# A change to a kernel

A Trainium2 kernel in Tile for eight cores. Each change is traced through the code before it is run; then its result is given, and at the end why.

## The inputs

From the reference program:

~~~python
D_MODEL = 1024
BATCH = 1
SEQ = 512
DEPTH = 1
HEAD_DIM = 64
DIL_GROUPS = ((128, 1), (512, 4), (2048, 16))
A_HEADS_PER_GROUP = 4
A_HEADS = A_HEADS_PER_GROUP * len(DIL_GROUPS)
A_OUT = A_HEADS_PER_GROUP * HEAD_DIM
B_HEADS = 4
B_V_DIM = 2 * HEAD_DIM
B_OUT = B_HEADS * B_V_DIM
C_HEADS = 4
C_OUT = C_HEADS * HEAD_DIM
IDX_HEADS = 8
IDX_DIM = 64
TOPK_MAX = 256
D_FF = 2816
NUM_BUCKETS = 32
MAX_DISTANCE = 2048
BIAS_HEADS = A_HEADS + B_HEADS + C_HEADS
Q_BLOCK = 128
RMS_EPS = 1e-6
A_QKV_COLS = 3 * A_HEADS * HEAD_DIM
B_QK_COLS = 4 * B_HEADS * HEAD_DIM
B_V_COLS = B_HEADS * B_V_DIM
C_COLS = C_HEADS * HEAD_DIM + 2 * HEAD_DIM
IDX_COLS = IDX_HEADS * IDX_DIM + IDX_DIM + IDX_HEADS
GATE_COLS = 3 * D_MODEL
N_IN = A_QKV_COLS + B_QK_COLS + B_V_COLS + C_COLS + IDX_COLS + GATE_COLS
kernel_name = "hybrid_gated_dilated_diff_dsa_macaron"
_drawn_inputs = setup_float32
def setup_float32(seed: int = 0) -> dict:
    key = jax.random.key(0)
    ks = jax.random.split(key, 20)
    f32 = jnp.float32
    def dense(k, shape, fan_in):
        return jax.random.normal(k, shape, f32) * fan_in ** -0.5
    def gain(k, shape):
        return 1.0 + 0.05 * jax.random.normal(k, shape, f32)
    return {
        "x": jax.random.normal(ks[0], (BATCH, SEQ, D_MODEL), f32),
        "rel_bias": 0.5 * jax.random.normal(ks[1], (NUM_BUCKETS, BIAS_HEADS), f32),
        "ffn1_norm": gain(ks[2], (DEPTH, D_MODEL)),
        "ffn1_w_gate": dense(ks[3], (DEPTH, D_MODEL, D_FF), D_MODEL),
        "ffn1_w_up": dense(ks[4], (DEPTH, D_MODEL, D_FF), D_MODEL),
        "ffn1_w_down": dense(ks[5], (DEPTH, D_FF, D_MODEL), D_FF),
        "mix_norm": gain(ks[6], (DEPTH, D_MODEL)),
        "w_in": dense(ks[7], (DEPTH, D_MODEL, N_IN), D_MODEL),
        "qk_gain": gain(ks[8], (DEPTH, 3, 2, HEAD_DIM)),
        "diff_lambda": 0.1 * jax.random.normal(ks[9], (DEPTH, 4, HEAD_DIM), f32),
        "diff_out_norm": gain(ks[10], (DEPTH, B_V_DIM)),
        "w_branch_a": dense(ks[11], (DEPTH, A_OUT, D_MODEL), A_OUT),
        "w_branch_b": dense(ks[12], (DEPTH, B_OUT, D_MODEL), B_OUT),
        "w_branch_c": dense(ks[13], (DEPTH, C_OUT, D_MODEL), C_OUT),
        "w_out": dense(ks[14], (DEPTH, D_MODEL, D_MODEL), D_MODEL),
        "ffn2_norm": gain(ks[15], (DEPTH, D_MODEL)),
        "ffn2_w_gate": dense(ks[16], (DEPTH, D_MODEL, D_FF), D_MODEL),
        "ffn2_w_up": dense(ks[17], (DEPTH, D_MODEL, D_FF), D_MODEL),
        "ffn2_w_down": dense(ks[18], (DEPTH, D_FF, D_MODEL), D_FF),
    }
def setup_float32(seed=0):
    import zlib
    import numpy as np
    out = dict(_drawn_inputs(seed))
    spreads = {}
    factors = {'diff_lambda': 6.548, 'ffn2_norm': 3.155}
    for name, (base, spread) in spreads.items():
        noise = np.random.default_rng([zlib.crc32(name.encode()), seed]).standard_normal(out[name].shape)
        drawn = base * np.exp(spread * noise) if base else spread * noise
        out[name] = __import__('jax').numpy.asarray(drawn.astype(out[name].dtype))
    for name, factor in factors.items():
        out[name] = (out[name] * factor).astype(out[name].dtype)
    return out
def setup_inputs():
    return {k: jnp.asarray(v).astype(jnp.bfloat16) for k, v in setup_float32(0).items()}
~~~

## The kernel

This version passes the check below. Parts that the changes do not touch are left out, as marked.

~~~python
import contextlib
import math
import numpy as np
import ml_dtypes
import concourse.bass as bass
from concourse import mybir
AF = mybir.ActivationFunctionType
ALU = mybir.AluOpType
AX = mybir.AxisListType
BF = mybir.dt.bfloat16
F32 = mybir.dt.float32
CORES = ("core_a", "core_b", "hbm")
# ... lines 13 to 35 left out
C_ID, C_PERM, C_SEL, C_ID2, C_E0, C_E1, C_ONE, C_CLS, C_END = 0, 128, 256, 512, 576, 704, 832, 960, 988
# ... lines 37 to 47 left out
    for h2 in range(2):
# ... lines 49 to 62 left out
def kernel(tc, ins, outs):
    nc = tc.nc
    PE, DVE, ACT, POOL, SP = nc.tensor, nc.vector, nc.scalar, nc.gpsimd, nc.sync
    x, out = ins["x"], outs[0]
    def sync_dep(inst, on, why="order"):
# ... lines 68 to 70 left out
    def order(inst, on):
        tc.add_manual_dep(
            inst.ins, on.ins.name,
            mybir.DependencyInfo(mybir.DependencyClass.NoSync, mybir.DependencyReason.DATA), reason="order")
    ET = mybir.EngineType
    with tc.sbuf_pool(name="sb", bufs=1) as sb, tc.psum_pool(name="psum", bufs=6) as pp, \
            tc.manual_schedule(engines={ET.SP, ET.PE, ET.DVE, ET.Activation, ET.Pool}):
        def ps(shape, dt=F32, name="ps", tag="ps", bufs=6):
            return pp.tile(shape, dt, name=name, tag=tag, bufs=bufs)
        cst = sb.tile([128, C_END], BF, name="cst")
# ... lines 81 to 84 left out
        pw0 = ps([128, 512])
        for _ in range(6):
            PE.matmul(pw0[:], lhsT=wrm[:, 0:128], rhs=wrm[:], start=True, stop=True)
        for t in range(2):
            SP.dma_start(out=xt[:, t, :], in_=x[0, t * 128:(t + 1) * 128, :])
        idt = sb.tile([128, 128], BF, name="idt")
        SP.dma_start(out=idt[:], in_=ctab[:, C_ID:C_ID + 128])
        grow = sb.tile([16, 128], BF, name="grow")
        DVE.memset(grow[:], 0.0)
        SP.dma_start(out=grow[0:8, :], in_=ins["ffn1_norm"][0].rearrange("(k p) -> k p", p=128))
        for t in range(2, 4):
            SP.dma_start(out=xt[:, t, :], in_=x[0, t * 128:(t + 1) * 128, :])
        perm = cst[:, C_PERM:C_PERM + 128]
        ident = idt[:]
        ident2 = cst[:, C_ID2:C_ID2 + 64]
        E0 = cst[:, C_E0:C_E0 + 128]
        E1 = cst[:, C_E1:C_E1 + 128]
        onesb = sb.tile([128, 128], BF, name="onesb")
        DVE.memset(onesb[:], 1.0)
        mhalf = sb.tile([128, 8], F32, name="mhalf")
        DVE.memset(mhalf[:], -0.5)
        qA = sb.tile([128, 8, 128], BF, name="qA")
        POOL.memset(qA[:], 0.0)
        warm = sb.tile([128, 1], F32, name="warm")
        silu0 = ACT.activation(warm[:], mhalf[:, 0:1], AF.Silu)
        def load_ffn(n, eng, gate=None):
# ... lines 111 to 114 left out
            for w_, nm in ((wg, "gate"), (wu, "up")):
                v = ins[f"ffn{n}_w_{nm}"][0].rearrange("(k p) f -> p k f", p=128)
                for h in range(2):
                    l.append(eng.dma_start(out=w_[:, 4 * h:4 * h + 4, :], in_=v[:, 4 * h:4 * h + 4, :]))
            d = ins[f"ffn{n}_w_down"][0]
            l.append(eng.dma_start(out=wd[:, 0:2, :], in_=d[0:256, :].rearrange("(m p) f -> p m f", p=128)))
            l.append(eng.dma_start(out=wd[:96, 2, :], in_=d[256:352, :]))
            if gate is not None:
                sync_dep(l[0], gate)
            return wg, wu, wd, l
        f1 = load_ffn("1", SP)
        win = ins["w_in"][0]
        def load_cols(c0, n, name, tag=None):
            t_ = sb.tile([128, 8, n], BF, name=name, tag=tag or name)
            i_ = SP.dma_start(out=t_[:], in_=win[:, c0:c0 + n].rearrange("(k p) f -> p k f", p=128))
            return t_, i_
        SP.dma_start(out=cst[:], in_=ctab[:])
        rb = sb.tile([36, 25], BF, name="rb")
        oh = sb.tile([36, 1024], BF, name="oh", tag="f2k", bufs=4)
        rbl = sb.tile([32, 20], BF, name="rbl")
# ... lines 135 to 147 stand in the diff
        for hf in range(2):
            SP.dma_start(out=xo[hf * 64:(hf + 1) * 64, :],
# ... lines 150 to 161 stand in the diff
        PE.transpose(pg1[:], grow[:], ident[0:16, 0:16])
        DVE.tensor_copy(g1f[:], pg1[:])
        rsb1 = sb.tile([128, 512], BF, name="rsb1", tag="rsbm")
        prs = ps([128, 512], name="prs", tag="acc", bufs=2)
        for th in range(2):
            for kk in range(4):
                pt = ps([128, 2, 2, 128])
                for k in range(2):
                    for t in range(2):
                        c0 = (kk * 2 + k) * 128
                        PE.matmul(pt[:, k, t, :], lhsT=xt[:, 2 * th + t, c0:c0 + 128], rhs=ident, start=True, stop=True)
                for k in range(2):
                    kc = kk * 2 + k
                    o = xT[:, kc, th * 256:(th + 1) * 256]
                    i_ = pt[:, k].rearrange("p t c -> p (t c)")
                    if k == 0:
                        ACT.activation(o, i_, AF.Copy, scale=g1f[:, kc:kc + 1])
                    else:
                        DVE.tensor_scalar(o, i_, g1f[:, kc:kc + 1], None, op0=ALU.mult)
        ssx = sb.tile([128, 4], F32, name="ssx")
        for t in (1, 0, 3, 2):
            junk = sb.tile([128, 1024], BF, name="junk", tag="f2k", bufs=4)
            if t % 2 == 0:
                ACT.activation(junk[:], xt[:, t, :], AF.Square, accum_out=ssx[:, t:t + 1])
            else:
                DVE.scalar_tensor_tensor(junk[:], xt[:, t, :], 1.0, xt[:, t, :], op0=ALU.mult, op1=ALU.mult,
                                         accum_out=ssx[:, t:t + 1])
        DVE.tensor_scalar(ssx[:], ssx[:], 1.0 / 1024, EPS, op0=ALU.mult, op1=ALU.add)
        rsx = sb.tile([128, 4], F32, name="rsx")
        POOL.tensor_tensor(rsx[:], ssx[:], mhalf[:, 0:4], op=ALU.pow)
        def x_scale():
            for t in range(4):
                dg = sb.tile([128, 128], BF, name="dgx", bufs=2)
                DVE.tensor_scalar(dg[:], ident, rsx[:, t:t + 1], None, op0=ALU.mult)
                PE.matmul(prs[:, t * 128:(t + 1) * 128], lhsT=onesb[:], rhs=dg[:], start=True, stop=True)
            ACT.copy(rsb1[:], prs[:])
        def rs_piece(cc, rc, part, t, n=None):
            c_ = slice(0, 1024) if n is None else slice(n * 512, (n + 1) * 512)
            i_ = t if n is None else t + n
            inc = cc.remote_dma_broadcast_einops(
                rc[:, t, c_], part[:, t, c_], remote_sem=cc.sems[i_],
                rearrange="R (S q) f -> S (R q) f", sizes=dict(S=8))
            cc.wait_inc(cc.sems[i_], inc, acquire=[rc[:, t, c_]])
        def ffn(rhs, rsb, w, stream, hook=None, table=None, extra=(), extra_sems=0, then=None, ks=range(8)):
            rc = sb.tile([128, 4, 1024], BF, name="rc" + stream, tag="tc")
# ... lines 207 to 210 left out
            def up(m, s, parts=(0, 1)):
                m0, mm = MS[m]
                if 0 in parts:
                    pgs[m, s] = ps([128, 512])
                for p_ in parts:
                    for k in ks[4 * p_:4 * p_ + 4]:
                        PE.matmul(pgs[m, s][:mm, :], lhsT=(wg, wu)[s][:, k, m0:m0 + mm], rhs=rhs(k),
                                  start=k == ks[0], stop=k == ks[7])
            def gate(m):
                mm = MS[m][1]
                g_ = sb.tile([128, 512], F32, name="gs", tag="f2k", bufs=4)
                DVE.tensor_tensor(g_[:mm, :], pgs[m, 0][:mm, :], rsb[:mm], op=ALU.mult)
# ... lines 223 to 225 left out
                DVE.tensor_tensor(u_[:mm, :], pgs[m, 1][:mm, :], rsb[:mm], op=ALU.mult)
# ... lines 227 to 256 left out
            with tc.collective(replica_groups=GROUP, shared_outs=[rc[:], *extra], sems=5 + extra_sems, stream=stream) as cc:
                for t in range(4):
                    for n in range(2):
                        down(t, n, (2,) if t < 2 else (0, 1, 2))
                        o = part[:, t, n * 512:(n + 1) * 512]
                        last = (ACT.copy if n == 0 else DVE.tensor_copy)(o, pds[t, n][:])
                        if t == 3:
                            rs_piece(cc, rc, part, t, n)
                    if t < 3:
                        rs_piece(cc, rc, part, t)
                    if t == 2:
                        trig = cc.last_trigger
                if then is not None:
                    then(rc, cc)
            return rc, trig
        def rs_sum(rc, adds, ts=range(4), name="px"):
            px = ps([128, 512], name=name, tag="acc", bufs=2)
            for i, a in enumerate(adds):
                PE.matmul(px[:], lhsT=ident, rhs=a, start=i == 0, stop=False, skip_group_check=True)
            for t in ts:
                for hf in range(2):
                    PE.matmul(px[hf * 64:(hf + 1) * 64, :], lhsT=cst[:, C_SEL + t * 64:C_SEL + (t + 1) * 64],
                              rhs=rc[:, t, hf * 512:(hf + 1) * 512], start=False, stop=t == ts[-1],
                              skip_group_check=True)
            return px
        def split_bf(p_, nm):
            hi_ = sb.tile([128, 512], BF, name=nm + "h")
            lo_ = sb.tile([128, 512], BF, name=nm + "l")
            ACT.copy(hi_[:], p_[:])
            DVE.tensor_tensor(lo_[:], p_[:], hi_[:], op=ALU.subtract)
            return [hi_[:], lo_[:]]
# ... lines 288 to 292 left out
        def build_table():
            DVE.tensor_copy(rb[:], cst[0:36, C_CLS:C_CLS + 25])
            rv = rb[0:32, 0:24].rearrange("p (h a) -> p h a", h=2)
            DVE.tensor_copy(rv[:, :, 0:6], rbl[:, 0:12].rearrange("p (a h) -> p h a", h=2))
            DVE.tensor_copy(rv[:, :, 6:10], rbl[:, 12:16].unsqueeze(1).to_broadcast([32, 2, 4]))
            DVE.tensor_copy(rv[:, :, 10:12], rbl[:, 16:20].rearrange("p (h a) -> p h a", h=2))
            for n in range(2):
                pb = ps([25, 512])
                PE.matmul(pb[:], lhsT=rb[:], rhs=oh[:, n * 512:(n + 1) * 512], start=True, stop=True)
                (ACT.copy if n == 0 else DVE.tensor_copy)(tbs[:, n * 512:(n + 1) * 512], pb[:])
            SP.dma_start(out=bdr[:], in_=tbs[:])
            load_own(Wv, 1536, 128, 0)
            load_own(Wv, 3328, 64, 128)
            for c0, n, d0 in ((0, 128, 0), (768, 128, 128), (2304, 64, 256), (2816, 64, 320)):
                load_own(Wqk, c0, n, d0)
            for h2 in range(2):
                a = bdr[24:25, bass.ds(shift + h2 * 256, 384 + 15 + 256)]
                SP.dma_start(out=mrev[h2 * 64:(h2 + 1) * 64, :], in_=view(a, [[128, 4], [1, 16], [1, 256]]))
        Wqk = sb.tile([128, 8, 384], BF, name="Wqk")
        Wv = sb.tile([128, 8, 192], BF, name="Wv")
        colB = (pid % 2) * 256 + (pid // 2) * 64
        def load_own(w_, c0, n, d0):
            o_ = c0 + (pid * 128 if n == 128 else pid * 64 if c0 == 3328 else colB)
# ... lines 316 to 356 stand in the diff
            pr = ps([128, 64])
            PE.matmul(pr[:], lhsT=onesb[0:64, :], rhs=dg[:], start=True, stop=True)
            DVE.tensor_copy(dst, pr[:])
        def warm_pe(n):
            pw_ = ps([128, 512])
            for _ in range(n):
                PE.matmul(pw_[:], lhsT=ident, rhs=cst[:, 0:512], start=True, stop=True)
        kci = sb.tile([64, 128], BF, name="kci")
        kci_all = sb.tile([64, 8, 128], BF, name="kci_all")
        vC = sb.tile([64, 64], BF, name="vC")
# ... lines 367 to 372 left out
        kA_all = sb.tile([128, 8, 512], BF, name="kA_all")
        kB_all = sb.tile([64, 8, 512], BF, name="kB_all")
        qA_all = sb.tile([128, 8, 128], BF, name="qA_all")
        qB_all = sb.tile([64, 8, 64], BF, name="qB_all")
        vA_all = sb.tile([128, 8, 512], BF, name="vA_all")
        vB_all = sb.tile([128, 8, 256], BF, name="vB_all")
        hT_all = [sb.tile([128, 8, 64, 4], BF, name="hT_all%d" % i) for i in range(2)]
        oT_all = sb.tile([128, 8, 8 * 64], BF, name="oT_all", tag="tB")
        oT = sb.tile([128, 8, 64], BF, name="oT")
        gg = sb.tile([128, 3], F32, name="gg")
# ... lines 383 to 388 stand in the diff
            cc.wait_inc(cc.sems[n], inc, acquire=[dst])
            return cc.last_trigger
        def hl(k):
            return hT[:, k // 4, :, k % 4]
        def proj(parts, hook=None, name="pj"):
            p_ = ps([128, 512], name=name)
            for k in range(8):
                if k == 4 and hook is not None:
                    hook()
                for hf, c0, rhs, n in parts:
# ... lines 399 to 407 stand in the diff
            DVE.reduce_sum(ss[pr, :nh], sq[pr, :nh], axis=AX.X)
            rs = sb.tile([128, 6], F32, name="qrs", bufs=4)
# ... lines 410 to 418 stand in the diff
            return al[:, :, a * 64:(a + 1) * 64].rearrange("p R (t q) -> p t R q", t=4)
        s0 = sb.tile([128, 256], F32, name="s0", tag="s0")
        wk = sb.tile([128, 256], F32, name="wk", tag="wk")
        lst = sb.tile([128, 132], F32, name="lst")
        tk_state = [0]
        def topk(n):
            for _ in range(n):
# ... lines 426 to 430 left out
                sl = lst[:, 1 + 8 * r:9 + 8 * r]
                if second:
                    DVE.match_replace(wk[:], sl, src[:], -BIG)
                else:
                    DVE.max(sl, src[:])
        def st_logits(bias_i, lhs, rhs):
            L = ps([128, 512])
            bi = bias[:, bias_i, :].rearrange("p (t R q) -> p R t q", t=4, R=8)
            PE.matmul(L[:], lhsT=perm, rhs=bi, start=True, stop=False, skip_group_check=True)
            if isinstance(lhs, list):
                for m in range(2):
                    PE.matmul(L[m * 64:(m + 1) * 64, :], lhsT=lhs[m], rhs=rhs[m], start=False, stop=m == 1,
                              skip_group_check=True)
            else:
                PE.matmul(L[:], lhsT=lhs, rhs=rhs, start=False, stop=True, skip_group_check=True)
            return L
        def st_exp(L, nm, s_):
            P = sb.tile([128, 512], BF, name="P", tag="P", bufs=8)
            ACT.activation(P[:], L[:], AF.Exp, bias=nm, accum_out=s_)
            return P
        def st_soft(L):
            nm = sb.tile([128, 1], F32, name="nm", bufs=4)
            DVE.tensor_reduce(nm[:], L[:], AX.X, ALU.max, negate=True)
            s_ = sb.tile([128, 1], F32, name="s_", bufs=4)
            return st_exp(L, nm[:], s_[:]), s_
        def st_diag(s_, w, second=None):
            DVE.reciprocal(s_[:], s_[:])
            dg = sb.tile([128, w], BF, name="dg%d" % w, bufs=6 if w == 128 else 3)
            DVE.tensor_scalar(dg[:], ident2 if w == 64 else ident, s_[:], second, op0=ALU.mult,
                              **({} if second is None else dict(op1=ALU.mult)))
            return dg
        def tr_mm(P, dg, w):
            pt = ps([128, 4, w])
            for t in range(4):
                PE.matmul(pt[:, t, :], lhsT=P[:, t * 128:(t + 1) * 128], rhs=dg[:], start=True, stop=True)
            return pt
        def tr_put(pt, w, eng):
            PT = sb.tile([128, 4, w], BF, name="PT%d" % w, tag="PT", bufs=8)
            (ACT.copy if eng is ACT else DVE.tensor_copy)(PT[:], pt[:])
            return PT
        oc_box = []
        def unit_c(i):
            L = ps([128, 512])
            PE.matmul(L[:], lhsT=perm, rhs=bias[:, 10 + i, :], start=True, stop=False, skip_group_check=True)
            PE.matmul(L[:], lhsT=qcT[:, i, :], rhs=kta(kci_all, 0), start=False, stop=False, skip_group_check=True)
            yield
            PE.matmul(L[:, 0:256], lhsT=E0, rhs=madd[:], start=False, stop=False, skip_group_check=True)
            PE.matmul(L[:, 256:512], lhsT=E1, rhs=madd[:], start=False, stop=True, skip_group_check=True)
# ... lines 479 to 481 left out
            dg = st_diag(s_, 128)
            pt = tr_mm(P, dg, 128)
            yield
            PT = tr_put(pt, 128, (DVE, ACT)[i])
            yield
            if i == 0:
                oc_box.append(ps([128, 128], name="oc", tag="acc", bufs=2))
            for t in range(4):
                PE.matmul(oc_box[0][i * 64:(i + 1) * 64, :], lhsT=vC_all[:, t, :], rhs=PT[:, t, :],
                          start=t == 0, stop=t == 3)
            if i == 1:
                DVE.tensor_copy(oT[:, 6:8, :].rearrange("p h j -> p (h j)"), oc_box[0][:])
        def adv(*gens):
            for g in gens:
# ... lines 496 to 504 stand in the diff
        DVE.tensor_scalar(don[:], graw[:, 6:7], 0.8, None, op0=ALU.mult)
        lp = sb.tile([128, 2, 64], F32, name="lp")
        dlv = dlr[:].rearrange("p (a b e) -> p a b e", a=2, b=2)
        DVE.tensor_tensor(lp[:], dlv[:, :, 0, :], dlv[:, :, 1, :], op=ALU.mult)
        ls = sb.tile([128, 2], F32, name="ls")
        DVE.reduce_sum(ls[:], lp[:], axis=AX.X)
        le = sb.tile([128, 2], F32, name="le")
        ACT.activation(le[:], ls[:], AF.Exp)
        DVE.memset(cvec[0:64], 1.0)
        DVE.scalar_tensor_tensor(cvec[64:128], le[64:128, 1:2], -0.2, le[64:128, 0:1],
# ... lines 515 to 543 stand in the diff
            PE.transpose(pk[:], ckn[:], ident)
            DVE.tensor_copy(kci[:], pk[:])
        p1 = proj([(0, 0, lambda k: wI2[:, k, 128:384], 256), (1, 0, lambda k: wI2[:, k, 384:640], 256)], put_kci)
        warm_pe(2)
# ... lines 548 to 556 stand in the diff
        for t in range(4):
            for h2 in range(2):
                a = bdr[h2 * 12:h2 * 12 + 12, bass.ds(shift + 128 * t, 15 + 512)]
                SP.dma_start(out=bias[h2 * 64 + t * 16:h2 * 64 + t * 16 + 16, :, :],
                             in_=view(a, [[1, 16], [1024, 12], [1, 512]]))
        for b in (1, 2, 0):
            SP.dma_start(out=wG[:, b], in_=win[:, bass.ds(4808 + b * 1024 + pid * 128, 128)].rearrange(
                "(k p) f -> p k f", p=128))
        wb = sb.tile([128, 8, 128], BF, name="wb")
        pq = ps([64, 4, 128], BF)
        for i in range(4):
            PE.transpose(pq[:, i, :], qi[:, i * 64:(i + 1) * 64], ident)
        qiT = sb.tile([64, 4, 128], BF, name="qiT")
        ACT.copy(qiT[:], pq[:])
# ... lines 571 to 585 stand in the diff
            PE.matmul(pr[:], lhsT=qiT[:, i, :], rhs=kta(kci_all, 1), start=True, stop=True)
            rl = sb.tile([128, 512], BF, name="rl", tag="P", bufs=8)
            ACT.activation(rl[:], pr[:], AF.Relu)
            rls.append(rl)
# ... lines 590 to 595 stand in the diff
        qk_cols(1, 0)
        qk_cols(1, 1)
        qk_stat(1)
        sc = ps([128, 256])
        PE.matmul(sc[:], lhsT=perm, rhs=mrev[:], start=True, stop=False, skip_group_check=True)
        for i in range(4):
            for hf in range(2):
                PE.matmul(sc[hf * 64:(hf + 1) * 64, :], lhsT=Dw[:, i, :], rhs=rls[i][:, hf * 256:(hf + 1) * 256],
                          start=False, stop=i == 3, skip_group_check=True)
        ACT.copy(s0[:], sc[:])
        qk_cols(2, 0)
        qk_cols(2, 1)
        qk_cols(3, 0)
        qk_cols(3, 1)
        qk_norm(0)
        topk(2)
        qk_norm(1)
        qk_stat(2)
        topk(2)
        qk_stat(3)
        qk_norm(2)
        topk(2)
        def v_cols(tp):
# ... lines 619 to 625 stand in the diff
            for i in range(2):
                kf = kn[2 * tp + i][:].rearrange("p h e -> p (h e)")
                PE.transpose(pt[0:64, 2, i, :], kf[:, 256:320], ident)
                PE.transpose(pt[0:64, 3, i, :], kf[:, 320:384], ident)
            for i in range(2):
                kf = kn[2 * tp + i][:].rearrange("p h e -> p (h e)")
                PE.transpose(pt[:, 0, i, :], kf[:, 0:128], ident)
                PE.transpose(pt[:, 1, i, :], kf[:, 128:256], ident)
            def qdst(q_, r, h):
                return q_[r, 4 * tp:4 * tp + 4, h * 64:h * 64 + 64].rearrange("p (t R) j -> p t R j", t=2)
            def qsrc(r, c):
                return pt[r, c].rearrange("p t (R j) -> p t R j", R=2)
            ACT.copy(kB[:, 2 * tp:2 * tp + 2, :], pt[0:64, 3])
            ACT.activation(qdst(qB, slice(0, 64), 0), qsrc(slice(0, 64), 2), AF.Copy, scale=gg[0:64, 1:2])
            ACT.copy(kA[:, 2 * tp:2 * tp + 2, :], pt[:, 1])
            for h in range(2):
# ... lines 642 to 648 stand in the diff
        qk_norm(3)
# ... lines 650 to 656 stand in the diff
        bcast(cc, 4, kB_all[:], kB[:].rearrange("p t j -> p (t j)"))
        bcast(cc, 5, qB_all[:], qB[:], "R p S f -> S p R f", a2a=True)
        bcast(cc, 6, vB_all[:], vB[:].rearrange("p t j -> p (t j)"))
        bcast(cc, 7, kA_all[:], kA[:].rearrange("p t j -> p (t j)"))
        bcast(cc, 8, qA_all[:], qA[:], "R p S f -> S p R f", a2a=True)
        ACT.copy(vA[:, 0:2, :], pva[:, :, 0:128])
        ACT.copy(vA[:, 2:4, :], pvb[:, :, 0:128])
        trig_av = bcast(cc, 9, vA_all[:], vA[:].rearrange("p t j -> p (t j)"))
        es.close()
        for k0, k1, nm_ in ((0, 2, "a"), (2, 6, "b"), (6, 8, "c")):
            l_ = SP.dma_start(out=wb[:, k0:k1, :], in_=ins["w_branch_" + nm_][0].rearrange("(k p) f -> p k f", p=128))
            if k0 == 0:
# ... lines 669 to 675 stand in the diff
        def gather_o(n, k0, k1):
            return bcast(cco, n, oT_all[:, :, k0 * 64:k1 * 64], oT[:, k0:k1, :].rearrange("p k j -> p (k j)"))
        def hrhs(al, k):
            return al[:, :, k * 64:(k + 1) * 64].rearrange("p R (t q) -> p t R q", t=4)
        tht = sb.tile([128, 3, 512], BF, name="tht", tag="act")
        def gate(b, later=False):
# ... lines 682 to 688 stand in the diff
        pt3 = ps([64, 2, 128], BF)
        for i in range(2):
            PE.transpose(pt3[:, i, :], qn3[:, i, :], ident)
        qcT = sb.tile([64, 2, 128], BF, name="qcT")
        ACT.activation(qcT[:], pt3[:], AF.Copy, scale=gg[0:64, 2:3])
        gate(1)
        LB, PB, SB, WB = [], [], [], []
        for h in range(4):
            LB.append(st_logits(6 + h, [qB_all[:, 2 * h + m, :] for m in range(2)],
                                [kB_all[:, 2 * h + m, :] for m in range(2)]))
        def a_logit(p_, g, mx):
            a = 2 * g + p_
            L = st_logits(a, qA_all[:, a, :], kA_all[:, a, :])
            DVE.tensor_reduce(mx[:, g:g + 1], L[:], AX.X, ALU.max, negate=True)
            return L
        def a_max(mx):
            nm = sb.tile([128, 1], F32, name="nmA", bufs=2)
            DVE.tensor_reduce(nm[:], mx[:], AX.X, ALU.min)
            return nm
# ... lines 708 to 711 left out
        def a_av(p_, g, pv, PT):
            a = 2 * g + p_
            for t in range(4):
                PE.matmul(pv, lhsT=vA_all[:, a, t * 128:(t + 1) * 128],
                          rhs=PT[:, t, :], start=(g == 0 and t == 0), stop=(g == 2 and t == 3))
        mxs = [sb.tile([128, 3], F32, name="mxA", bufs=2) for _ in range(2)]
        sms = [sb.tile([128, 3], F32, name="smA", bufs=2) for _ in range(2)]
# ... lines 719 to 724 left out
        for pr in range(2):
            pt = ps([128, 2, 4, 64])
            for i in range(2):
                dg = st_diag(SB[2 * pr + i], 64, cvec[:])
                for t in range(4):
                    PE.matmul(pt[:, i, t, :], lhsT=PB[2 * pr + i][:, t * 128:(t + 1) * 128], rhs=dg[:],
                              start=True, stop=True)
            WT = sb.tile([128, 2, 4, 64], BF, name="WT", tag="PT", bufs=8)
            ACT.copy(WT[:], pt[:])
# ... lines 734 to 741 left out
        po = ps([128, 2, 128], name="po", tag="acc", bufs=2)
        for h in range(4):
            r = slice((h // 2) * 64, (h // 2) * 64 + 64)
# ... lines 745 to 749 left out
        for i in range(2):
            ACT.activation(osq[:], po[:, i, :], AF.Square, scale=128 ** -0.5, accum_out=oss[:, i:i + 1])
        obs = sb.tile([128, 2, 128], BF, name="obs")
        ACT.copy(obs[:], po[:])
# ... lines 754 to 779 left out
        for i in range(2):
            dg = sb.tile([128, 128], BF, name="dg128", bufs=6)
# ... lines 782 to 800 left out
        pvA = ps([128, 2, 128], name="pvA", tag="acc", bufs=2)
# ... lines 802 to 808 left out
        def branch(kts, **kw):
            pb = ps([128, 512], **kw)
# ... lines 811 to 813 left out
        def gated(b, pb, y_, c0=0, c1=512):
            DVE.scalar_tensor_tensor(y_[:, c0:c1], tht[:, b, c0:c1], 1.0, pb[:, c0:c1], op0=ALU.add, op1=ALU.mult)
# ... lines 816 to 818 left out
        for r in range(2):
            r_ = slice(r * 64, r * 64 + 64)
            ACT.copy(oT[r_, 0:2, :], pvA[r_, :, r_])
# ... lines 822 to 826 left out
        def out_mm(t, n, i, last=False):
            if (t, n) not in pds:
                pds[t, n] = ps([128, 512])
                first = True
            else:
                first = False
            PE.matmul(pds[t, n][:], lhsT=yb[i][:, t * 128:(t + 1) * 128], rhs=wo[:, n * 512:(n + 1) * 512],
                      start=first, stop=last)
        pb2 = branch((6, 7), name="pb2", tag="acc", bufs=2)
        gated(2, pb2, yb[1])
        warm_pe(3)
        pb0 = branch((0, 1), name="pb2", tag="acc", bufs=2)
        for c0, c1 in ((0, 256), (256, 512)):
            DVE.tensor_tensor(yb[3][:, c0:c1], yb[0][:, c0:c1], yb[1][:, c0:c1], op=ALU.add)
# ... lines 841 to 843 left out
        for c0 in range(0, 512, 128):
            gated(0, pb0, yb[2], c0, c0 + 128)
        rcm = sb.tile([128, 4, 1024], BF, name="rcm", tag="tc")
        partm = sb.tile([128, 4, 1024], BF, name="partm", tag="tB")
        h2 = sb.tile([128, 8, 64], BF, name="h2", tag="wk")
# ... lines 849 to 851 left out
        with tc.collective(replica_groups=GROUP, shared_outs=[rcm[:], h2a[:], h2s[:]], sems=8, stream="rsm") as cc:
            for t in range(4):
                for n in range(2):
# ... lines 855 to 858 left out
                    o = partm[:, t, n * 512:(n + 1) * 512]
                    if n == 0:
                        last_m = ACT.copy(o, pd[:])
                    else:
                        DVE.tensor_copy(o, pd[:])
                    if t == 3:
                        rs_piece(cc, rcm, partm, t, n)
# ... lines 866 to 876 stand in the diff
            bcast(cc, 7, h2s[:], h2r[:])
# ... lines 878 to 883 stand in the diff
        groups = ((0, 1), (2, 3))
        def finish(rc, cc, pc):
            ts = groups[pc]
            px2 = rs_sum(rc, x2, ts=ts)
            fin = sb.tile([128, 512], BF, name="fin", tag="s1k", bufs=3)
            ACT.copy(fin[:], px2[:])
            n_ = 0
            rows = [slice(c * 64 + ts[0] * 16, c * 64 + ts[-1] * 16 + 16) for c in range(2)]
            for r_ in rows:
                n_ += cc.remote_dma_broadcast_einops(fina[r_], fin[r_, :], remote_sem=cc.sems[5 + pc],
                                                     repeat="R p f -> S p R f")
            cc.wait_inc(cc.sems[5 + pc], n_, acquire=[fina[r_] for r_ in rows])
        def finish_rest(rc, cc):
            finish(rc, cc, 0)
            finish(rc, cc, 1)
        ffn(lambda k: hrhs(h2a[:, FK.index(k) // 4], FK.index(k) % 4), rsb2[:], f2, "rs2", extra=(fina[0:64], fina[64:128]), extra_sems=2,
            then=finish_rest, ks=FK)
        for ts in groups:
            for c in range(2):
                for t in ts:
                    (SP if t % 2 == 0 else ACT).dma_start(
                        out=ov[c, t], in_=fina[c * 64 + t * 16:c * 64 + t * 16 + 16, :, :])
~~~

## The check

Each version is built for the chip and then run in the instruction-level simulator with its race detector on. The run must end, and the outputs must be finite and agree with the reference within bounds. A version can fail by a data race, a semaphore race, a deadlock, NaN or inf, wrong values, a read of memory that it has not written, or a refusal by the build. The simulator fills memory that was never written with NaN and refuses most reads of bytes that still belong to an earlier tile. Tile gives a tile its slot at its first write; tiles of one tag take their slots in the order in which the code first writes them, while other ready work may be reordered; a deadlock over slots is found when the kernel is built.

## Change 1, to the kernel above

~~~diff
--- before.py
+++ after.py
@@ -135,13 +135,8 @@
         SP.dma_start(out=rbl[:], in_=ins["rel_bias"][:, :])
         SP.dma_start(out=oh[:], in_=nc.inline_tensor(_onehot_table(), name="ohtab")[:])
         wI2, _ = load_cols(4096, 712, "wI2")
-        gmix = sb.tile([128, 512], BF, name="gmix")
-        gf2 = sb.tile([128, 512], BF, name="gf2")
         def view(a, dims):
             return bass.AP(tensor=a.tensor, offset=a.offset, ap=dims)
-        def load_gain(tl, nm):
-            SP.dma_start(out=tl[:], in_=view(ins[nm][0:1, :], [[512, 2], [0, 64], [1, 512]]))
-        load_gain(gmix, "mix_norm")
         pid = nc.sync.partition_id()
         xo = sb.tile([128, 512], BF, name="xo")
         xrow = x[0].rearrange("(a q) f -> a (q f)", q=16)
@@ -150,12 +145,14 @@
                          in_=view(xrow[bass.ds(pid, 25), hf * 512:(hf + 1) * 512], [[131072, 4], [1024, 16], [1, 512]]))
         dlr = sb.tile([128, 256], BF, name="dlr")
         SP.dma_start(out=dlr[:], in_=ins["diff_lambda"].rearrange("o a e -> o (a e)").to_broadcast([128, 256]))
-        grow2 = sb.tile([16, 128], BF, name="grow2")
+        grow2 = sb.tile([32, 128], BF, name="grow2")
         DVE.memset(grow2[:], 0.0)
         qg = ins["qk_gain"][0].rearrange("b s e -> (b s) e")
         for h in range(2):
             SP.dma_start(out=grow2[0:6, h * 64:(h + 1) * 64], in_=qg)
         SP.dma_start(out=grow2[6:7, :], in_=ins["diff_out_norm"][:, :])
+        for r_, nm in ((8, "mix_norm"), (16, "ffn2_norm")):
+            SP.dma_start(out=grow2[r_:r_ + 8, :], in_=ins[nm][0].rearrange("(k p) -> k p", p=128))
         xT = sb.tile([128, 8, 512], BF, name="xT", tag="tB")
         g1f = sb.tile([128, 16], F32, name="g1f")
         pg1 = ps([128, 16], BF)
@@ -316,41 +313,43 @@
             return SP.dma_start(out=w_[:, :, d0:d0 + n],
                                 in_=win[:, bass.ds(o_, n)].rearrange("(k p) f -> p k f", p=128))
         rc1, trig1 = ffn(lambda k: xT[:, k, :], rsb1[:], f1, "rs1", hook=x_scale, table=build_table)
-        halves = sb.tile([128, 128], F32, name="halves")
-        DVE.tensor_scalar(halves[:, 0:64], ident2, 1.0 / 1024, None, op0=ALU.mult)
-        DVE.tensor_scalar(halves[:, 64:128], ident2, 1.0 / 1024, None, op0=ALU.mult)
         FK = (0, 1, 4, 5, 2, 3, 6, 7)
-        def raw_T(xf, g, hT, engs, rs=None):
-            if rs is not None:
-                rs = rs()
-            xg = sb.tile([128, 512], BF, name="nxg", tag="s1k", bufs=3)
+        def sum_T(rc, first):
+            pts = [ps([128, 4, 64], name="pT") for _ in range(2)]
+            first(pts)
+            for t in range(4):
+                for sl in sorted(range(8), key=lambda l: FK[l] // 4):
+                    PE.matmul(pts[sl // 4][:, sl % 4, :], lhsT=rc[:, t, FK[sl] * 128:(FK[sl] + 1) * 128],
+                              rhs=cst[:, C_SEL + t * 64:C_SEL + (t + 1) * 64], start=False, stop=t == 3,
+                              skip_group_check=True)
+            return pts
+        def gain_T(pts, g0, hT):
+            gv = graw[:, g0:g0 + 8].rearrange("p (h s i) -> p s h i", h=2, s=2)
             for s in range(2):
-                c_ = slice(s * 256, (s + 1) * 256)
-                DVE.tensor_tensor(xg[:, c_], xf[:, c_], g[:, c_], op=ALU.mult)
-            rhs = ident
-            if rs is not None:
-                dg = sb.tile([128, 128], BF, name="dgn")
-                DVE.tensor_scalar(dg[:], ident, rs[:], None, op0=ALU.mult)
-                rhs = dg[:]
-            for s in range(2):
-                hv = hT(s)
-                pt = ps([128, 2, 128])
-                for i in range(2):
-                    PE.matmul(pt[:, i, :], lhsT=xg[:, (2 * s + i) * 128:(2 * s + i + 1) * 128], rhs=rhs,
-                              start=True, stop=True)
-                (ACT.copy if engs[s] is ACT else DVE.tensor_copy)(
-                    hv, pt[:].rearrange("p i (h j) -> p i h j", h=2))
-        def stats(xf):
-            sq = sb.tile([128, 512], BF, name="nsq", tag="s1k", bufs=3)
-            ss = sb.tile([128, 1], F32, name="nss", bufs=2)
-            ACT.activation(sq[:], xf[:], AF.Square, accum_out=ss[:])
+                DVE.tensor_tensor(hT(s), pts[s][:].rearrange("p (h i) j -> p h i j", h=2),
+                                  gv[:, s].unsqueeze(3).to_broadcast([128, 2, 2, 64]), op=ALU.mult)
+        def squares_T(pts):
+            sq = [sb.tile([128, 4, 64], BF, name="nsq%d" % i, bufs=2) for i in range(2)]
+            for s in (1, 0):
+                ACT.activation(sq[s][:], pts[s][:], AF.Square, scale=1.0 / 32)
+            return sq
+        def stats(sq):
             pm = ps([128, 1])
-            PE.matmul(pm[:], lhsT=halves[:], rhs=ss[:], start=True, stop=True)
+            for hf in range(2):
+                for sl in range(8):
+                    PE.matmul(pm[hf * 64:(hf + 1) * 64, :], lhsT=sq[sl // 4][:, sl % 4, :], rhs=onesb[:, 0:1],
+                              start=sl == 0, stop=sl == 7)
             rs = sb.tile([128, 1], F32, name="nrs", bufs=2)
             ms = sb.tile([128, 1], F32, name="nms", bufs=2)
             ACT.activation(ms[:], pm[:], AF.Copy, bias=EPS)
             POOL.tensor_tensor(rs[:], ms[:], mhalf[:, 0:1], op=ALU.pow)
             return rs
+        def split_T(pts, nm):
+            hi_, lo_ = ([sb.tile([128, 4, 64], BF, name="%s%d%d" % (nm, j, i)) for i in range(2)] for j in range(2))
+            for s in range(2):
+                ACT.copy(hi_[s][:], pts[s][:])
+                DVE.tensor_tensor(lo_[s][:], pts[s][:], hi_[s][:], op=ALU.subtract)
+            return hi_, lo_
         def rs_row(rs, dst):
             dg = sb.tile([64, 64], BF, name="rdg", bufs=2)
             DVE.tensor_scalar(dg[:], ident2[0:64], rs[0:64], None, op0=ALU.mult)
@@ -383,6 +382,9 @@
         don = sb.tile([128, 1], F32, name="don")
         cvec = sb.tile([128, 1], F32, name="cvec")
         hT = sb.tile([128, 2, 64, 4], BF, name="hT")
+        rsr = sb.tile([128, 64], BF, name="rsr")
+        rsr_all = sb.tile([128, 8, 64], BF, name="rsr_all")
+        hTn_all = sb.tile([128, 2, 8, 64, 4], BF, name="hTn_all", tag="tc")
         def bcast(cc, n, dst, src, pattern="R p f -> S p R f", a2a=False, **kw):
             inc = cc.remote_dma_broadcast_einops(dst, src, remote_sem=cc.sems[n],
                                                  **{"rearrange" if a2a else "repeat": pattern}, **kw)
@@ -399,9 +401,9 @@
                     PE.matmul(p_[hf * 64:(hf + 1) * 64, c0:c0 + n], lhsT=hl(k), rhs=rhs(FK[k]),
                               start=k == 0, stop=k == 7)
             return p_
-        def qk_sq(pv, nh, pr=slice(0, 128)):
+        def qk_sq(pv, nh, sc8, pr=slice(0, 128)):
             sq = sb.tile([128, 6, 64], F32, name="qsq", tag="f2k", bufs=4)
-            ACT.activation(sq[pr, :nh], pv, AF.Square, scale=0.125)
+            ACT.activation(sq[pr, :nh], pv, AF.Square, scale=sc8[pr])
             return sq
         def qk_rs(sq, nh, pr=slice(0, 128)):
             ss = sb.tile([128, 6], F32, name="qss", bufs=4)
@@ -410,9 +412,9 @@
             DVE.tensor_scalar(ss[pr, :nh], ss[pr, :nh], EPS, None, op0=ALU.add)
             POOL.tensor_tensor(rs[pr, :nh], ss[pr, :nh], mhalf[pr, :nh], op=ALU.pow)
             return rs
-        def qk_mul(dst, pv, rs, nh, pr=slice(0, 128)):
-            DVE.tensor_tensor(dst, pv, rs[pr, :nh].unsqueeze(2).to_broadcast([pr.stop - pr.start, nh, 64]),
-                              op=ALU.mult)
+        def qk_mul(dst, pv, rs, nh, sc, pr=slice(0, 128)):
+            DVE.scalar_tensor_tensor(dst, pv, sc[pr], rs[pr, :nh].unsqueeze(2).to_broadcast([pr.stop - pr.start, nh, 64]),
+                                     op0=ALU.mult, op1=ALU.mult)
         def hd(p_, nh, pr=slice(0, 128)):
             return p_[pr, 0:nh * 64].rearrange("p (h e) -> p h e", e=64)
         def kta(al, a):
@@ -496,9 +498,9 @@
                 next(g, None)
         DVE.memset(lst[:, 0:1], BIG)
         warm_pe(4)
-        pgr = ps([128, 16], BF)
-        PE.transpose(pgr[:], grow2[:], ident[0:16, 0:16])
-        graw = sb.tile([128, 16], F32, name="graw")
+        pgr = ps([128, 32], BF)
+        PE.transpose(pgr[:], grow2[:], ident[0:32, 0:32])
+        graw = sb.tile([128, 32], F32, name="graw")
         DVE.tensor_copy(graw[:], pgr[:])
         grv = graw[:, 0:6].rearrange("p (b s) -> p b s", s=2)
         DVE.scalar_tensor_tensor(gg[:], grv[:, :, 0], 0.125, grv[:, :, 1], op0=ALU.mult, op1=ALU.mult)
@@ -515,29 +517,41 @@
                                  op0=ALU.add, op1=ALU.subtract)
         es = contextlib.ExitStack()
         atts = [hT_all[0][:], hT_all[1][:], kci_all[:], vC_all[:], kB_all[:], qB_all[:], vB_all[:],
-                kA_all[:], qA_all[:], vA_all[:]]
+                kA_all[:], qA_all[:], vA_all[:], rsr_all[:]]
         cc = es.enter_context(tc.collective(replica_groups=GROUP, shared_outs=atts, sems=len(atts), stream="att"))
-        px = rs_sum(rc1, [xo[:]])
-        raw_T(px, gmix, lambda s: hT[:, s].rearrange("p j (h i) -> p i h j", h=2), (DVE, ACT), rs=lambda: stats(px))
-        for s in range(2):
-            bcast(cc, s, hT_all[s][:].rearrange("p R j k -> p R (j k)"), hT[:, s].rearrange("p j k -> p (j k)"))
-        x1 = split_bf(px, "x1")
+        def x_T(pts):
+            for sl in range(8):
+                r = slice(FK[sl] // 4 * 64, FK[sl] // 4 * 64 + 64)
+                c0 = FK[sl] % 4 * 128
+                PE.matmul(pts[sl // 4][:, sl % 4, :], lhsT=xo[r, c0:c0 + 128], rhs=ident2[r, :],
+                          start=True, stop=False, skip_group_check=True)
+        pT = sum_T(rc1, x_T)
+        gain_T(pT, 8, lambda s: hT[:, s].rearrange("p j (h i) -> p h i j", h=2))
+        bcast(cc, 0, hT_all[0][:].rearrange("p R j k -> p R (j k)"), hT[:, 0].rearrange("p j k -> p (j k)"))
+        sqT = squares_T(pT)
         lo, hi = slice(0, 64), slice(64, 128)
         p2 = ps([128, 512])
         for k in range(8):
+            if k == 4:
+                rs1 = stats(sqT)
             PE.matmul(p2[0:64, 0:128], lhsT=hl(k), rhs=wI2[:, FK[k], 0:128], start=k == 0, stop=k == 7)
             PE.matmul(p2[64:128, 0:72], lhsT=hl(k), rhs=wI2[:, FK[k], 640:712], start=k == 0, stop=k == 7)
-        sq2 = qk_sq(hd(p2, 1, lo), 1, lo)
+        bcast(cc, 1, hT_all[1][:].rearrange("p R j k -> p R (j k)"), hT[:, 1].rearrange("p j k -> p (j k)"))
+        rs18 = sb.tile([128, 1], F32, name="rs18")
+        DVE.tensor_scalar(rs18[:], rs1[:], 0.125, None, op0=ALU.mult)
+        sq2 = qk_sq(hd(p2, 1, lo), 1, rs18, lo)
         for k in range(8):
             PE.matmul(p2[0:64, 128:136], lhsT=hl(k), rhs=wI2[:, FK[k], 704:712], start=k == 0, stop=k == 7)
         ckn = sb.tile([128, 64], BF, name="ckn")
-        ACT.copy(ckn[64:128, :], p2[64:128, 0:64])
-        ACT.copy(vC[:], p2[0:64, 64:128])
+        ACT.activation(ckn[64:128, :], p2[64:128, 0:64], AF.Copy, scale=rs1[hi])
+        ACT.activation(vC[:], p2[0:64, 64:128], AF.Copy, scale=rs1[lo])
+        rs_row(rs1, rsr[:])
         rck = qk_rs(sq2, 1, lo)
-        qk_mul(ckn[0:64].rearrange("p (o e) -> p o e", o=1), hd(p2, 1, lo), rck, 1, lo)
+        qk_mul(ckn[0:64].rearrange("p (o e) -> p o e", o=1), hd(p2, 1, lo), rck, 1, rs1, lo)
+        bcast(cc, 10, rsr_all[:], rsr[:])
         wix = sb.tile([128, 4], F32, name="wix")
-        DVE.tensor_copy(wix[0:64, :], p2[0:64, 128:132])
-        DVE.tensor_copy(wix[64:128, :], p2[64:128, 68:72])
+        DVE.tensor_scalar(wix[0:64, :], p2[0:64, 128:132], rs1[lo], None, op0=ALU.mult)
+        DVE.tensor_scalar(wix[64:128, :], p2[64:128, 68:72], rs1[hi], None, op0=ALU.mult)
         Dw = sb.tile([128, 4, 64], BF, name="Dw")
         pk = ps([64, 128], BF)
         def put_kci():
@@ -548,9 +562,14 @@
         trig_1 = bcast(cc, 2, kci_all[:], kci[:])
         bcast(cc, 3, vC_all[:], vC[:], "R (a q) f -> S (R q) a f", sizes=dict(a=4))
         qi = sb.tile([128, 256], BF, name="qi")
-        ACT.copy(qi[:], p1[:, 0:256])
+        ACT.activation(qi[:], p1[:, 0:256], AF.Copy, scale=rs1[:])
+        x1T = split_T(pT, "x1T")
         DVE.tensor_tensor(Dw[:], ident2.unsqueeze(1).to_broadcast([128, 4, 64]),
                           wix[:].unsqueeze(2).to_broadcast([128, 4, 64]), op=ALU.mult)
+        for s in range(2):
+            for R_ in (slice(0, 4), slice(4, 8)):
+                DVE.tensor_tensor(hTn_all[:, s, R_], hT_all[s][:, R_],
+                                  rsr_all[:, R_].unsqueeze(3).to_broadcast([128, 4, 64, 4]), op=ALU.mult)
         wG = sb.tile([128, 3, 8, 128], BF, name="wG")
         wIq, ld = load_cols(3840, 256, "wIq")
         sync_dep(ld, trig_1)
@@ -571,15 +590,23 @@
         pqk = [ps([128, 512], name="pqk", **(dict(tag="acc", bufs=2) if t < 2 else {})) for t in range(4)]
         kn = [sb.tile([128, 6, 64], BF, name="kn%d" % t) for t in range(4)]
         rsq = {}
-        def hw(k, t):
-            return hT_all[k // 4][:, 2 * t:2 * t + 2, :, k % 4].rearrange("p R j -> p (R j)")
+        def hw(k, t, al=None):
+            return (hT_all[k // 4] if al is None else al[:, k // 4])[:, 2 * t:2 * t + 2, :, k % 4].rearrange("p R j -> p (R j)")
+        rst = sb.tile([128, 2, 4], F32, name="rst")
+        def tok_scales():
+            pr = ps([128, 4])
+            for t in range(4):
+                PE.matmul(pr[:, t:t + 1], lhsT=rsr_all[0:1, 2 * t:2 * t + 2, :].rearrange("p R j -> p (R j)"),
+                          rhs=onesb[0:1, 0:1], start=True, stop=True)
+            ACT.activation(rst[:, 1, :], pr[:], AF.Copy, scale=0.125)
+            ACT.copy(rst[:, 0, :], pr[:])
         def qk_cols(t, s):
             for k in range(4 * s, 4 * s + 4):
                 PE.matmul(pqk[t][:, 0:384], lhsT=hw(k, t), rhs=Wqk[:, FK[k], :], start=k == 0, stop=k == 7)
         def qk_stat(t):
-            rsq[t] = qk_rs(qk_sq(hd(pqk[t], 6), 6), 6)
+            rsq[t] = qk_rs(qk_sq(hd(pqk[t], 6), 6, rst[:, 1, t:t + 1]), 6)
         def qk_norm(t):
-            qk_mul(kn[t][:], hd(pqk[t], 6), rsq[t], 6)
+            qk_mul(kn[t][:], hd(pqk[t], 6), rsq[t], 6, rst[:, 0, t:t + 1])
         rls = []
         def idx_relu(i):
             pr = ps([128, 512])
@@ -590,6 +617,7 @@
         qk_cols(0, 0)
         warm_pe(2)
         qk_cols(0, 1)
+        tok_scales()
         qk_stat(0)
         for i in range(4):
             idx_relu(i)
@@ -619,7 +647,7 @@
             pv = ps([128, 2, 192], name="pv")
             for i in range(2):
                 for k in range(8):
-                    PE.matmul(pv[:, i, :], lhsT=hw(k, 2 * tp + i), rhs=Wv[:, FK[k], :], start=k == 0, stop=k == 7)
+                    PE.matmul(pv[:, i, :], lhsT=hw(k, 2 * tp + i, hTn_all), rhs=Wv[:, FK[k], :], start=k == 0, stop=k == 7)
             return pv
         def qk_out(tp):
             pt = ps([128, 4, 2, 128], BF, name="pqkT")
@@ -642,7 +670,7 @@
                 r = slice(h * 64, (h + 1) * 64)
                 ACT.activation(qdst(qA, r, h), qsrc(r, 0), AF.Copy, scale=gg[r, 0:1])
         pq3 = proj([(0, 0, lambda k: wIq[:, k, 0:128], 128), (1, 0, lambda k: wIq[:, k, 128:256], 128)])
-        sqc = qk_sq(hd(pq3, 2), 2)
+        sqc = qk_sq(hd(pq3, 2), 2, rs18)
         rqc = qk_rs(sqc, 2)
         qk_out(0)
         pva = v_cols(0)
@@ -650,7 +678,7 @@
         qk_out(1)
         pvb = v_cols(1)
         qn3 = sb.tile([128, 2, 64], BF, name="qn3")
-        qk_mul(qn3[:], hd(pq3, 2), rqc, 2)
+        qk_mul(qn3[:], hd(pq3, 2), rqc, 2, rs1)
         topk(11)
         ACT.copy(vB[:, 0:2, :], pva[:, :, 128:192])
         ACT.copy(vB[:, 2:4, :], pvb[:, :, 128:192])
@@ -669,7 +697,6 @@
                 sync_dep(l_, trig_av)
         wo = sb.tile([128, 1024], BF, name="wo")
         SP.dma_start(out=wo[:], in_=ins["w_out"][0])
-        load_gain(gf2, "ffn2_norm")
         f2 = load_ffn("2", SP)
         cco = es.enter_context(tc.collective(
             replica_groups=GROUP, shared_outs=[oT_all[:]], sems=3, stream="o"))
@@ -682,7 +709,7 @@
             pg = ps([128, 512])
             for k in range(8):
                 PE.matmul(pg[:], lhsT=wG[:, b, FK[k], :],
-                          rhs=hT_all[k // 4][:, :, :, k % 4].rearrange("p R (t q) -> p t R q", t=4),
+                          rhs=hTn_all[:, k // 4, :, :, k % 4].rearrange("p R (t q) -> p t R q", t=4),
                           start=k == 0, stop=k == 7)
             act_ = lambda: ACT.activation(tht[:, b, :], pg[:], AF.Tanh, scale=0.5)
             return act_ if later else act_()
@@ -866,11 +893,16 @@
                 if t < 3:
                     rs_piece(cc, rcm, partm, t)
             silu1 = ACT.activation(warm[:], mhalf[:, 0:1], AF.Silu)
-            pz = rs_sum(rcm, x1)
-            raw_T(pz, gf2, lambda s: h2[:, 4 * s:4 * s + 4].rearrange("p (h i) j -> p i h j", h=2), (DVE, ACT))
+            def x1_T(pts):
+                for s in range(2):
+                    for i in range(2):
+                        PE.matmul(pts[s][:], lhsT=ident, rhs=x1T[i][s][:], start=i == 0, stop=False, skip_group_check=True)
+            pT2 = sum_T(rcm, x1_T)
+            gain_T(pT2, 16, lambda s: h2[:, 4 * s:4 * s + 4].rearrange("p (h i) j -> p h i j", h=2))
+            sqT2 = squares_T(pT2)
             warm_pe(2)
             bcast(cc, 5, h2a[:, 0], h2[:, 0:4].rearrange("p k j -> p (k j)"))
-            rs2 = stats(pz)
+            rs2 = stats(sqT2)
             bcast(cc, 6, h2a[:, 1], h2[:, 4:8].rearrange("p k j -> p (k j)"))
             warm_pe(3)
             rs_row(rs2, h2r[:])
@@ -878,6 +910,13 @@
         rsb2 = sb.tile([128, 512], BF, name="rsb2", tag="rsbm")
         POOL.tensor_copy(rsb2[:].rearrange("p (t R q) -> p t R q", t=4, R=8),
                          h2s[:].rearrange("p R (t q) -> p t R q", t=4))
+        x2T = split_T(pT2, "x2T")
+        pz = ps([128, 512], name="pz", tag="acc", bufs=2)
+        for sl in range(8):
+            fc = FK[sl]
+            for i in range(2):
+                PE.matmul(pz[fc // 4 * 64:fc // 4 * 64 + 64, fc % 4 * 128:fc % 4 * 128 + 128],
+                          lhsT=x2T[i][sl // 4][:, sl % 4, :], rhs=ident, start=i == 0, stop=i == 1, skip_group_check=True)
         x2 = split_bf(pz, "x2")
         fina = sb.tile([128, 8, 512], BF, name="fina")
         ov = out[0].rearrange("(t R q) (c f) -> c t q R f", t=4, R=8, c=2)
~~~

### Trace

1. The hunks, in order.
   - Loads: `gmix`, `gf2` and `load_gain` go. `grow2` grows from 16 to 32 rows, with `mix_norm` in rows 8-15 and `ffn2_norm` in rows 16-23.
   - Helpers: `halves`, `raw_T` and the old `stats` go. `sum_T`, `gain_T`, `squares_T`, the new `stats` and `split_T` arrive, with two `pT` PSUM tiles of [128,4,64] F32 (tag `ps`, 1 KiB per partition each).
   - Buffers: `rsr`, `rsr_all`, and `hTn_all` on tag `tc`.
   - `qk_sq` and `qk_mul` take per-partition scales; `graw` is widened to 32 columns.
   - Attention collective: an 11th shared output and semaphore 10. `x_T` seeds the sum, and `rs1` is applied after the projections.
   - `x1T` and `hTn_all` are made; `tok_scales` makes `rst`. `v_cols` and `gate` read `hTn_all`.
   - Second norm: `x1_T`, `pT2`, `sqT2`. Then `x2T`, and `pz` on tag `acc`.

2. Gains. `PE.transpose(pgr[:], grow2[:], ident[0:32, 0:32])` turns 32 rows into 32 columns. The memset covers all of `grow2`, so rows 7 and 24-31 hold zero. Gain chunk k lands in `graw[:, 8+k]` or `graw[:, 16+k]`. In `gain_T`, k = 4h+2s+i. Tile s, slot 2h+i holds FK[4s+2h+i]: for s=0 that is 0,1,4,5, and the formula gives 0,1,4,5. For s=1 it is 2,3,6,7 in both. Closed. Each `DVE.tensor_tensor` there has one PSUM input and one SBUF input, which is legal.

3. `x_T`, first trips. Slots 0 to 3 go to `pts[0]`, slots 4 to 7 to `pts[1]`. The write is `PE.matmul(pts[sl // 4][:, sl % 4, :], ..., start=True, stop=False, skip_group_check=True)`.
   - sl=0: FK 0, r = 0:64, c0 = 0, columns 0-63 of the tile.
   - sl=1: FK 1, r = 0:64, c0 = 128, columns 64-127.
   - sl=2: FK 4, r = 64:128, c0 = 0, columns 128-191.
   - sl=3: FK 5, r = 64:128, c0 = 128, columns 192-255.
   The operands are legal in shape: K=64, M=128, N=64, and both operands start on the same partition. The features are right as well, since `xo` keeps features 512-1023 in partitions 64-127.

4. Do four `start=True` writes in one bank leave each seed open for accumulation? The Trainium skill's PSUM page says that a first matmul clears the written-bits, not the data, of the whole 2 KiB bank over the quadrants it writes. All four writes cover 128 partitions, hence all four quadrants, and `pts[0]` lies in one bank. The bits then run:
   - after sl=0: columns 0-63 set;
   - after sl=1: 0-63 cleared, 64-127 set;
   - after sl=2: only 128-191 set;
   - after sl=3: only 192-255 set.
   The data of all four seeds is still present, but the bits of three are clear.

5. What adds onto them next? `sum_T` calls `first(pts)` and then, at t=0, runs matmuls with `start=False, stop=t == 3`. The sort key FK[l]//4 orders the slots 0,1,4,5,2,3,6,7.
   - Slot 0, columns 0-63: bit clear, so the t=0 product overwrites the seed and sets the bit.
   - Slots 1 and 2: the same.
   - Slot 3: bit set, so it accumulates onto the seed.
   - t=1 to t=3: all bits are set, and all slots add.
   `pts[1]` behaves alike: slots 4, 5 and 6 lose their seed, slot 7 keeps it. `skip_group_check=True` only takes the group out of a check; no printed line sets the bits again.

6. Could the loss be harmless? The seed is `xo`, the core's share of `x`, the residual into the first FFN's sum. Slots 0,1,2,4,5,6 are FK chunks 0,1,4,2,3,6, so 768 of the 1024 features become the FFN sum alone. The old path used `rs_sum(rc1, [xo[:]])`, whose single start spans the whole [128,512] tile. With the new code `pT` feeds `hT`, `sqT` and `x1T`. `x1T` seeds `pT2`, then `x2T`, `pz`, `x2` and `fin`, which becomes the output. Unit-normal `x` is missing from six chunks, and all values stay finite. This is wrong by the order of the residual itself.

7. Is there also a collision? sl=1 uses rows 0-63 and sl=2 uses rows 64-127 of the array, back to back into one bank. The Trainium skill warns that TensorE writes from different row tiles into the same bank and quadrant collide, and that Tile gives them queue order only. `pts[1]` has the same pair at slots 5 and 6. On the chip this is a second hazard; whether the race detector reports it does not follow from the printed code, so it stays possible.

8. `x1_T`: for each s, i=0 starts over all 256 columns with `lhsT=ident` and i=1 adds. One start covers the tile, so `sum_T` accumulates properly. `pz`: each region's i=0 and i=1 are adjacent, and a later start clears bits of a finished region only. Closed. In `stats`, hf=0 and hf=1 write different quadrants; the squares at scale 1/32 over 1024 features give the mean. Closed.

9. PSUM slots. First writes on tag `ps` run `pT` twice, `p2`, `pm`, the `rs_row` tile, `p1`, `pk`. `pk` is the seventh, while `pT` stays live until `split_T`, which follows the `qi` copy on ACT. A strict rotation would make PE wait on ACT, and ACT on `p1`. Slots come from a free pool, and `pm` is free once `ms` has read it, so `pk` can take that slot. Closed under that rule.

10. `hTn_all` shares `tc` with `rc1`, whose last read is in `sum_T`, and with the later `rcm`. Its writer loop precedes `v_cols` and the gates. `rsr_all` comes with semaphore 10 and `wait_inc`, and the list has 11 entries. In `tok_scales` each start covers its own column and nothing accumulates across them. `rst` is filled before `qk_stat(0)`. Closed.

11. Scaling. `qk_sq` uses rs/8 inside the square, giving rs²p²/64, and `qk_mul` applies rs. `qi`, `wix`, `vC` and `ckn` each take `rs1`. The algebra holds.

12. Weighing. The overwritten `xo` seeds follow on every schedule from PE program order and the bank-wide clear. The row-tile collision is possible but not shown to be reported, and no deadlock or refusal was found. The forecast is finite, wrong outputs, from `x_T`'s repeated `start=True` within one bank.

Verdict before the run: it gives wrong values (chance of passing: 8 in 100).

### Result

The version failed with a data race.

~~~text
concourse.bass_interp.WorkerRaceCondition: Worker process crashed during simulation: 1 (exit code 1), 2 (exit code 1), 3 (exit code 1), 4 (exit code 1), 5 (exit code 1), 6 (exit code 1), 7 (exit code 1), 8 (exit code 1)
Worker 1 raised bass_rust.PsumBankConflict: PSUM bank conflict (core 0): PE WRITE(pT_456) and the earlier PE WRITE(pT_456) both use PSUM bank 5, partitions 0-31, and nothing orders them: the earlier instruction is PE instruction #248 and engine PE is only synchronized with PE instructions through #216. PSUM collision: two Tensor Engine matmuls from different row tiles (stationary operands at SBUF partitions 0 and 64, tiling mode 64x128) write the same PSUM bank quadrant (partitions 0-127 and 0-127) without ordering. The PE array runs different row tiles of one tiling mode concurrently; on trn2 [cut]
Prior Instruction I-459 :  PE Matmult out=[dt.float32@pT_456_set+64:[[256, 128], [1, 64]]] in=[dt.bfloat16@cst_102_set+512:[[988, 64], [1, 64]], dt.bfloat16@xo_149_set+128:[[512, 64], [1, 128]]] start_tensor_calc=True stop_tensor_calc=False tile_size=(64, 128) tile_position=(0, 0) ldweights=False  layer=timed_kernel
Current Instruction I-460 :  PE Matmult out=[dt.float32@pT_456_set+128:[[256, 128], [1, 64]]] in=[dt.bfloat16@cst_102_set+63744:[[988, 64], [1, 64]], dt.bfloat16@xo_149_set+32768:[[512, 64], [1, 128]]] start_tensor_calc=True stop_tensor_calc=False tile_size=(64, 128) tile_position=(64, 0) ldweights=False  layer=timed_kernel
Prior Instruction Traceback:
File "kernel.py", line 528, in kernel
pT = sum_T(rc1, x_T)
File "kernel.py", line 319, in sum_T
first(pts)
File "kernel.py", line 526, in x_T
PE.matmul(pts[sl // 4][:, sl % 4, :], lhsT=xo[r, c0:c0 + 128], rhs=ident2[r, :],
~~~

## Trying a fix

Step 7 found it: I-459 is slot 1 (+64, row tile 0), I-460 slot 2 (+128, row tile 64), both in `pT_456`, bank 5. The message is cut after "on trn2". The repair tried here uses one row tile and, for steps 4 and 5, one start per bank.

~~~diff
--- before.py
+++ after.py
@@ -522,8 +522,8 @@
         def x_T(pts):
             for sl in range(8):
-                r = slice(FK[sl] // 4 * 64, FK[sl] // 4 * 64 + 64)
+                r0 = FK[sl] // 4 * 64
                 c0 = FK[sl] % 4 * 128
-                PE.matmul(pts[sl // 4][:, sl % 4, :], lhsT=xo[r, c0:c0 + 128], rhs=ident2[r, :],
-                          start=True, stop=False, skip_group_check=True)
+                PE.matmul(pts[sl // 4][:, sl % 4, :], lhsT=xo[:, c0:c0 + 128], rhs=ident[:, r0:r0 + 64],
+                          start=sl % 4 == 0, stop=False, skip_group_check=True)
         pT = sum_T(rc1, x_T)
         gain_T(pT, 8, lambda s: hT[:, s].rearrange("p j (h i) -> p h i j", h=2))
~~~

With 128 rows per matmul, no two row tiles remain, and 64 columns of `ident` pick the same half of `xo`. The first start clears its bank's bits; the other three seeds overwrite and set theirs, so `sum_T` adds to all four. No tile or count changes. The main risk is a later race or a bf16 error beyond the bounds that the early stop hid; passing is still more likely. Chance of passing: 82 in 100.

The patched version passed the check.

The pass confirms that the build, the race detector and the bounds accept full-row seeds with one start per bank; the patched version was not run on a chip. The patch cures both faults and keeps the change, with the same eight seed matmuls. One row tile is not the only repair of the collision: seeds of different row tiles may also be written to different banks. Operands and `start` flags changed together, so neither half was tested alone. The printed code shows no other place to mend.

## Why change 1 failed

The deciding rule comes from the message and from the Trainium skill's PSUM page: TensorE writes from different row tiles of one tiling mode may not meet in one bank and quadrant unordered, whichever columns they use. Before the change, `rs_sum` fed `xo` through the full 128-row `ident`, so no second row tile existed.

The second fault has its own rule, from the same page: a start clears the written-bits of its whole bank over the quadrants it writes, so seeds that share a bank and quadrant and are still to be added onto may have only the first start. The old single start over [128, 512] met it.

A chip would be harmed too: that page reports error 1004 at four or more fp32 columns per matmul, and these write 64.

The trace in hindsight. Step 7 found the exact pair, sl=1 and sl=2, then left its report "possible" because "whether the race detector reports it does not follow from the printed code". The check runs with its detector on and lists data races as failures, and nothing orders the two matmuls beyond their place in the PE queue. A detected race ends the run at these writes, before any output is compared, so step 12 ranked the two faults in the wrong order.

Steps 4 to 6 hold: six of eight seeds lose their written-bits, and 768 features would lose `xo`. That follows from the skill's zero-region rule, but no run showed it alone, since the race came first. The patched version avoids it with `start=sl % 4 == 0`: the later three seeds of each bank find clear bits, overwrite and set them.

To carry over. When a change splits a matmul's contraction into stationary operands that lie in different row tiles of one tiling mode, such as those at partitions 0 and 64 here, check whether two of the row tiles write one PSUM bank quadrant with no wait or explicit drain that orders them; disjoint columns and PE queue order do not make such a pair safe.
